# A change to a kernel

A Trainium2 kernel in raw Bass. Each change is traced through the code before it is run; then its result is given, and at the end why.

## The inputs

From the reference program:

~~~python
D_MODEL = 1024
BATCH = 1
SEQ = 256
DEPTH = 2
HEAD_DIM = 64
SCALE = HEAD_DIM ** -0.5
ROPE_THETA = 10000.0
NORM_EPS = 1e-5
BAND = 128
A_HEADS = 8
A_KV_HEADS = 2
A_GROUP = A_HEADS // A_KV_HEADS
CMP_BLOCK = 32
CMP_STRIDE = 16
CMP_HIDDEN = 256
SEL_BLOCK = 64
SEL_TOPK = 16
NSA_WINDOW = 512
NSA_QBLOCK = 64
N_BRANCH = 3
B_HEADS = 8
B_KV_HEADS = 2
B_GROUP = B_HEADS // B_KV_HEADS
B_WINDOW = 128
C_HEADS = 16
C_PATTERNS = ((128, 1), (512, 4), (2048, 16))
A_Q = A_HEADS * HEAD_DIM
A_KV = A_KV_HEADS * HEAD_DIM
A_GATES = A_HEADS * N_BRANCH
B_Q = B_HEADS * HEAD_DIM
B_KV = B_KV_HEADS * HEAD_DIM
EVEN_IN = A_Q + 6 * A_KV + A_GATES + B_Q + 2 * B_KV
EVEN_MIX = A_Q + B_Q
ODD_IN = 3 * C_HEADS * HEAD_DIM
ODD_MIX = C_HEADS * HEAD_DIM
FFN_HIDDEN = -(-8 * D_MODEL // (3 * 256)) * 256
N_EVEN = (DEPTH + 1) // 2
N_ODD = DEPTH // 2
D_HEAD = 64
GRID_W = 64
Q_BLOCK = 128
RMS_EPS = 1e-6
H_A = D_MODEL // (2 * D_HEAD)
WIN_R = 8
WIN_C = 16
H_B = D_MODEL // (2 * D_HEAD)
def setup_inputs(seed=0):
    out = dict(first_inputs(seed))
    for name, value in second_inputs(seed + 1).items():
        if name != "x":
            out[name + "_2"] = value
    return out
def setup_inputs(seed=0):
    import zlib
    import numpy as np
    out = dict(_drawn_inputs(seed))
    spreads = {}
    factors = {'attn_norm': 4.511,
     'final_norm': 2.747,
     'cmp_pe_k': 8.0,
     'cmp_pe_v': 7.512,
     'sinks': 6.771,
     'gq_a_2': 6.423,
     'gk_a_2': 6.609,
     'rpb_a_2': 3.394,
     'gq_b_2': 8.0,
     'gk_b_2': 8.0,
     'g_cq_2': 8.0,
     'g_ckv_2': 5.942,
     'gq_c_2': 8.0,
     'gk_c_2': 8.0,
     'gq_d_2': 13.576,
     'lam_q1_2': 36.768,
     'lam_k1_2': 64.0,
     'lam_q2_2': 2.699,
     'lam_k2_2': 37.957,
     'gk_d_2': 4.001,
     'g_sub_d_2': 8.0}
    for name, (base, spread) in spreads.items():
        noise = np.random.default_rng([zlib.crc32(name.encode()), seed]).standard_normal(out[name].shape)
        drawn = base * np.exp(spread * noise) if base else spread * noise
        out[name] = __import__('jax').numpy.asarray(drawn.astype(out[name].dtype))
    for name, factor in factors.items():
        out[name] = (out[name] * factor).astype(out[name].dtype)
    return out
~~~

## The kernel

This version passes the check below. Parts that the changes do not touch are left out, as marked.

~~~python
import numpy as np
import concourse.bass as bass
from concourse import mybir
from contextlib import ExitStack
F32 = mybir.dt.float32
F32R = mybir.dt.float32r
BF16 = mybir.dt.bfloat16
ALU = mybir.AluOpType
ACT = mybir.ActivationFunctionType
AX = mybir.AxisListType
P = 128
T = 256
NT = T // P
D = 1024
KT = D // P
HD = 64
SCALE = HD ** -0.5
FFN = 2816
FT = FFN // P
# ... lines 20 to 39 left out
def stream():
# ... lines 41 to 45 left out
    def projection(name, which=None):
        tok, feat = COLS[name]
        for c, (_, w) in enumerate(tok + feat):
            if which is None or c in which:
                chunk(name, c, KT, w)
    def ffn(layer):
        for c in range(FT // 2):
            chunk(f"gu{layer}", c, KT, 512)
        for c in range(FT):
            chunk(f"down{layer}", c, 1, D)
# ... lines 56 to 71 left out
    chunk("w_out_o_2", 0, KT, 512, first=4)
    chunk("w_out_o_2", 1, KT, 512)
    return out
UNITS = stream()
FIRST, LAST = {}, {}
# ... lines 77 to 92 left out
BANK.update({DENSE["w_in_e"] + c: bank for c, bank in enumerate((2, 0, 2, 2, 2))})
BANK.update({DENSE["w_qkv_o"] + c: bank for c, bank in enumerate((2, 0, 2, 2, 2, 2))})
for _name in OUTS:
    BANK[DENSE[_name]], BANK[DENSE[_name] + 1] = 2, 0
BANK.update({DENSE["w_in_e_2"] + c: bank for c, bank in enumerate((0, 2, 0, 2, 2))})
for _name, _banks in [("w_in_o_2", (0, 2, 0)), ("w_cq_b_2", (2, 0)), ("w_ckv_b_2", (2, 0)), ("w_in_o_2b", (2,)),
                      ("gate_o", (2, 2)), ("gate_e", (2, 2))]:
    BANK.update({DENSE[_name] + c: bank for c, bank in enumerate(_banks)})
# ... lines 101 to 290 left out
def net(nc, a, out):
    ctx = ExitStack()
    sems = {}
    def sem(name):
        if name not in sems:
            sems[name] = ctx.enter_context(nc.semaphore(name))
        return sems[name]
    BASE = 16896
    cursor = [BASE]
    def place(name, shape, dtype=F32, at=None):
        size = 2 if dtype == BF16 else 4
        for n in shape[1:]:
            size *= n
        where = cursor[0] if at is None else at
        t = nc.alloc_sbuf_tensor_at(name, shape, dtype, offset=where)
        if at is None:
# ... lines 307 to 314 stand in the diff
    w_lo = place("w_lo", [P, RING, UNIT], F32R, at=w_at)
    table = place("table", [P, TABLE_COLS])
    gains = place("gains", [P, GAIN_COLS])
    gtab_at = cursor[0]
    gtab = place("gtab", [P, NT, 4, HD])
    w2 = place("w2", [P, 2, 192], at=gtab_at)
    gb = place("gb", [P, D])
    negm = place("negm", [P, 72, 2])
    den = place("den", [P, 72, 2])
    fac = place("fac", [P, 72, 2])
    small = place("small", [P, 736])
    pe_sb = place("pe_sb", [P, 2, 16])
    gsub = place("gsub", [P, 1])
    phase_at = cursor[0]
    z = place("z", [P, 6656])
    hA = place("hA", [P, NT, D])
    tmp = place("tmp", [P, 1536])
    extra = place("extra", [P, 3584])
    reg = place("reg", [P, 24, T])
    mixed_hi = place("mixed_hi", [P, KT, T], F32R, at=cursor[0] - 8 * 4 * T)
    mixed_lo = place("mixed_lo", [P, KT, T], F32R, at=cursor[0] - 24 * 4 * T - 4 * 3584)
    prob_at = cursor[0]
    prob = place("prob", [P, 4, 512])
    probT = place("probT", [P, 4, 512])
    assert cursor[0] <= 229368, cursor[0]
    hid_hi = place("hid_hi", [P, FT, T], F32R, at=phase_at)
# ... lines 341 to 350 stand in the diff
    rt = lambda n, w: tab(n).rearrange("p (t s d) -> p t s d", t=NT, s=2, d=w)
    rope, rope_q, rope_ax = rt("rope", HD), rt("rope_q", HD), rt("rope_ax", HD)
    rope_mla, rope_part = rt("rope_mla", 32), rt("rope_part", 16)
    cmask = tab("cmask").rearrange("p (t c) -> p t c", t=NT)
    masks = tab("masks").rearrange("p (m c) -> p m c", m=3)
    gain = lambda n: gains[:, GAIN[n][0]:GAIN[n][0] + GAIN[n][1]]
    sinks = gain("sinks")
    zw = lambda w: z[:, 0:NT * w].rearrange("p (t n) -> p t n", t=NT)
    z0, z1, z2, z3 = zw(2072), zw(3072), zw(2304), zw(1952)
    gT = z[:, 4608:6656].rearrange("p (k t) -> p k t", k=KT)
# ... lines 361 to 399 left out
    H1, KC, VC = OB + 1, 0, 64
# ... lines 401 to 405 left out
        return 0 if k == 4 else NORM_ORDER[k] * NORM_EVENTS[what]
    slot_full = [sem(f"slot_full_{s}") for s in range(RING)]
    hi_ready, lo_ready = sem("hi_ready"), sem("lo_ready")
    gates_ready = sem("gates_ready")
    units_used = sem("units_used")
    acc_free = [sem("acc_free_0"), sem("acc_free_1")]
    t_filled = sem("t_filled")
    t_drained = [sem("t_drained_even"), sem("t_drained_odd")]
    t_hi = sem("t_hi")
    scores_ready, max_ready, exp_ready = sem("scores_ready"), sem("max_ready"), sem("exp_ready")
# ... lines 416 to 421 stand in the diff
        s = w_raw[:, n % RING, 0:ks * w].rearrange("p (k n) -> p k n", k=ks)
        rows = slice(k0 * P, (k0 + ks) * P)
        if name[:2] == "gu":
            src = a["w_gate_up"][int(name[2])][rows].rearrange("(k p) n -> p k n", p=P)
            return [(s[:, :, 256 * g:256 * g + 256], src[:, :, g * FFN + c * 256:g * FFN + c * 256 + 256])
                    for g in range(2)]
        if name[:4] == "down":
            return [(s, a["w_down"][int(name[4])][c * P:c * P + P].rearrange("(k p) n -> p k n", p=P))]
        src = a[name][0][rows].rearrange("(k p) n -> p k n", p=P)
# ... lines 431 to 457 left out
        w, buf, lo = {"qp": (P, z0, 0), "qr": (P, hA, 0), "bq": (P, z0, 1304), "q": (P, z1, 0), "k": (P, z1, 1024),
                      "qa": (P, z2, 0), "ka": (P, z2, 512), "qb": (P, z2, 1536), "qd": (P, z3, 416),
                      "kd": (P, z3, 928), "qc": (MLA_D, lo_q, 0), "kc": (MLA_D, hA, 0)}[kind]
        return buf[:, t, lo + i * w:lo + (i + 1) * w]
    def pair_row(stage, kind, h):
        lo = HD * (h % 2)
        return reg[lo:lo + HD, BLOCK[stage][kind, h // 2], :]
    def dup_row(stage, kind, h, like):
        lo = HD * (like % 2)
# ... lines 467 to 474 left out
    def instances(stage):
        out = []
        if stage == "attn0":
            for q, br, odd in ((q, br, odd) for q, br in BRANCHES_0 for odd in range(2)):
                    h = 2 * q + odd
                    kk, vlo = (("ks", 896), ("kw", 1152))[br]
                    out.append(dict(q=pair_row("prep0", "qr", h), k=dup_row("prep0", kk, h // 4, h),
                                    bias=mask_rows(0), v=(z0, vlo + HD * (h // 4), HD), causal=True, half=h % 2,
                                    pair=h // 2, first=br == 0, last=False, gate=(h, br + 1)))
# ... lines 484 to 531 left out
    def mix_halves(stage):
        return (mixed_hi, mixed_lo) if stage == "attn1" else (hT_hi, hT_lo)
# ... lines 534 to 575 left out
        lo = 1024 if stage == "attn2" else 0
# ... lines 577 to 586 left out
    def _(sp):
        for t in range(NT):
            sp.dma_start(x[:, t, :], a["x"][0, t * P:(t + 1) * P, :]).then_inc(sem(f"x{t}_in"), 16)
        for n in range(len(UNITS)):
            if n >= RING:
                sp.wait_ge(units_used, n - RING + 1)
# ... lines 593 to 601 left out
    def _(pool):
# ... lines 603 to 661 left out
        for what, at in POOL_2:
# ... lines 663 to 671 left out
        for what, *at in POOL_3:
# ... lines 673 to 680 left out
            elif what == "ODG":
                pool.wait_ge(gates_ready, 1)
                pool.wait_ge(mix_hi, PAIR0["attn3"] + 4)
                g.tensor_tensor(odp, odp, gT[:, 4:8, :].rearrange("p (f h) t -> p f (h t)", f=2), ALU.mult)\
                 .then_inc(sem("od_gated"), 1)
    @block.scalar
    def _(act):
        n = nc.scalar
        split_to = [0]
        def split(upto):
            for u in range(split_to[0], min(upto, len(UNITS))):
                if UNITS[u][0] in WHOLE:
                    continue
                act.wait_ge(slot_full[u % RING], LANDED[u])
                if u >= RING:
                    act.wait_ge(units_used, u - RING + 1)
# ... lines 697 to 711 left out
        def high(k, t):
            for q in range(2):
                f = FILL[f"norm{k}", 2 * t + q]
                act.wait_ge(t_filled, f + 1)
                n.activation(norm_dst(hT_hi, 2 * t + q), ps[:, TB + f % 2, :].rearrange("p (b t) -> p b t", b=4),
# ... lines 717 to 723 left out
        def norm_down(layer, k):
            for t in range(NT):
                for c in range(2):
                    square(k, t, c, acc_free[t], DENSE[f"down{layer}"] + c + 1)
# ... lines 728 to 736 left out
        def take(name, c, dst, dense=None, done=None):
            d = DENSE[name] + c if dense is None else dense
            act.wait_ge(units_used, done)
            lo, w = dst[1:]
            n.activation(dst[0][:, 0, lo:lo + w], ps[:, BANK[d], 0:w], ACT.Copy).then_inc(acc_free[0], 1)
        def chunk(name, c, buf):
            done = LAST[name, c]
            split(done + AHEAD)
            take(name, c, (buf, *COLS[name][0][c]), done=done)
        def ffn(layer):
            split(LAST[f"gu{layer}", 0] + AHEAD)
            for t in range(NT):
                g = layer * FT + t
                if t:
                    act.wait_ge(units_used, LAST[f"gu{layer}", 0])
                else:
# ... lines 753 to 759 stand in the diff
                    act.wait_ge(t_filled, f + 1)
                    n.activation(hid_hi[:, 0:2, :].rearrange("p j t -> p (j t)"), ps[:, TB + f % 2, :], ACT.Copy)\
                     .then_inc(sem("first_hid_hi"), 1)
                g = layer * FT + j
# ... lines 764 to 775 stand in the diff
                split(LAST[f"down{layer}", j] + AHEAD)
        def mix_high(stage, e):
            p = inst_pair(stage, e)
            if stage in ("attn0", "attn1"):
                act.wait_ge(pv_done, INST0[stage] + e + 1)
                src = ps[:, OB + p % 2, 0:T]
            elif stage == "attn3" and p - PAIR0[stage] < 4:
                k = p - PAIR0[stage]
                act.wait_ge(pv_done, INST0[stage] + e + 1)
                n.activation(od[:, k, :], ps[:, OB + p % 2, 0:T], ACT.Copy)
                n.activation(od_sq_pair[:, k, :], ps[:, OB + p % 2, 0:T], ACT.Square).then_inc(mix_hi, 1)
# ... lines 787 to 804 left out
        take("w_in_e", 1, (z0, *COLS["w_in_e"][0][1]), done=LAST["w_in_e", 1])
# ... lines 806 to 844 left out
        def heads_0():
            for what, *at in ACT_0:
                if what == "hi":
                    split(unit_0(*at) + 1)
                elif what == "take":
                    take("w_in_e", at[0], (z0, *COLS["w_in_e"][0][at[0]]), done=LAST["w_in_e", at[0]])
# ... lines 851 to 861 left out
                elif what == "H1":
                    act.wait_ge(units_used, LAST["cmp_v_w1", 0])
# ... lines 864 to 877 left out
                elif what == "MH":
                    if at[0] == 0:
                        act.wait_ge(units_used, LAST["w_in_e", 4])
# ... lines 881 to 889 left out
        def heads_1():
            for what, *at in ACT_1:
                if what == "hi":
                    split(unit_1(*at) + 1)
                elif what == "take":
                    take("w_qkv_o", at[0], (z1, *COLS["w_qkv_o"][0][at[0]]), done=LAST["w_qkv_o", at[0]])
# ... lines 896 to 948 left out
        def sum_out(k):
# ... lines 950 to 952 left out
            n.activation(osum[:, k, :], ps[:, OB + p % 2, 0:T], ACT.Copy).then_inc(sem("sums_out"), 1)
        def heads_2():
            for what, *at in ACT_2:
                if what == "hi":
                    split(unit_2(*at) + 1)
                elif what == "take":
                    take("w_in_e_2", at[0], (z2, *COLS["w_in_e_2"][0][at[0]]), done=LAST["w_in_e_2", at[0]])
# ... lines 960 to 969 left out
                elif what == "gt":
                    act.wait_ge(units_used, LAST["w_in_e_2", at[0]])
# ... lines 972 to 974 left out
                elif what == "SILU":
# ... lines 976 to 978 left out
                    n.activation(every, every, ACT.Silu).then_inc(sem("gates2_ready"), 1)
# ... lines 980 to 985 left out
        def take_3(c):
            act.wait_ge(units_used, LAST[CHUNK_3[c]] if c else LAST["w_in_o_2", 0])
# ... lines 988 to 1005 left out
        def heads_3():
            for what, *at in ACT_3:
# ... lines 1008 to 1032 left out
                elif what == "gt":
                    c = at[0] - 6
                    act.wait_ge(units_used, LAST[CHUNK_3[at[0]]])
                    n.activation(gT[:, 4 * c:4 * c + 2, :].rearrange("p b t -> p (b t)"),
                                 ps[:, BANK[DENSE["gate_o"]], :], ACT.Copy).then_inc(acc_free[0], 1)
                elif what == "SILU":
# ... lines 1039 to 1041 left out
                    n.activation(every, every, ACT.Silu).then_inc(gates_ready, 1)
                elif what == "OH":
                    hf = at[0]
                    act.wait_ge(sem("od_normed"), hf + 1)
                    n.activation(hT_hi[:, 4 + 2 * hf:6 + 2 * hf, :].rearrange("p h t -> p (h t)"), odp[:, hf, :],
# ... lines 1047 to 1052 left out
    def _(dve):
# ... lines 1054 to 1060 left out
        def signal(ins, name, k=1):
            ins.then_inc(sem(name), 1)
            dve.wait_ge(sem(name), k)
        def split(upto):
            for u in range(split_to[0], min(upto, len(UNITS))):
                if UNITS[u][0] in WHOLE:
                    continue
# ... lines 1068 to 1072 left out
        def stats(k, t, eps, pieces):
            dve.wait_ge(norm_sem("ss", k), norm_at("ss", k) + pieces)
            v.scalar_tensor_tensor(out=ms[:, t:t + 1], in0=ss[:, 2 * t:2 * t + 1], scalar=eps,
                                   in1=ss[:, 2 * t + 1:2 * t + 2], op0=ALU.add, op1=ALU.add)\
             .then_inc(norm_sem("ms", k), 1)
        def scale(k, t, q, dst=None, g=None):
# ... lines 1079 to 1082 left out
            v.scalar_tensor_tensor(out=(hA if dst is None else dst)[:, t, cols], in0=x[:, t, cols],
                                   scalar=rstd[:, t:t + 1], in1=(gb if g is None else g)[:, cols],
                                   op0=ALU.mult, op1=ALU.mult).then_inc(norm_sem("h", k), 1)
        def low(k, fill):
            f = FILL[f"norm{k}", fill]
            dve.wait_ge(t_hi, NORM_HI[f"norm{k}"] + fill + 1)
            v.tensor_tensor(norm_dst(hT_lo, fill), ps[:, TB + f % 2, :].rearrange("p (b t) -> p b t", b=4),
                            norm_dst(hT_hi, fill).bitcast(F32), ALU.subtract).then_inc(t_drained[f % 2], 1)
# ... lines 1091 to 1112 left out
        def take(d, buf, lo, w, done):
            dve.wait_ge(units_used, done)
            v.tensor_copy(buf[:, 1, lo:lo + w], ps[:, BANK[d] + 1, 0:w]).then_inc(acc_free[1], 1)
        def chunk(name, c, buf):
            done = LAST[name, c]
            split(done + AHEAD)
            take(DENSE[name] + c, buf, *COLS[name][0][c], done)
            wait_taken(name, c + 1)
        def add(name, t, c):
            d = DENSE[name] + c
            cols = slice(c * 512, c * 512 + 512)
            v.tensor_tensor(x[:, t, cols], x[:, t, cols], ps[:, BANK[d] + t, :], ALU.add)\
# ... lines 1125 to 1127 left out
        def add_down(layer, t):
            name = f"down{layer}"
            if t == 0:
                dve.wait_ge(sem("down_first"), layer + 1)
            else:
                dve.wait_ge(units_used, LAST[name, FT - 1])
            add(name, t, 0)
            add(name, t, 1)
            added(name, t)
        def rotate(src, dst_list, rt_, H, half):
# ... lines 1138 to 1140 left out
            v.tensor_tensor(t_[:, :, :, 0:half], src[:, :, :, half:2 * half],
                            bc(sin[:, :, 0:half].unsqueeze(2), sh), ALU.mult)
            link(v.tensor_tensor(t_[:, :, :, half:2 * half], src[:, :, :, 0:half],
                                 bc(sin[:, :, half:2 * half].unsqueeze(2), sh), ALU.mult))
            first = dst_list[0]
            link(v.tensor_tensor(first, src, bc(cos.unsqueeze(2), [P, NT, H, 2 * half]), ALU.mult))
            for dst in reversed(dst_list):
                link(v.tensor_tensor(dst, first, t_, ALU.add))
        def ffn(layer):
            f = FILL[f"hidden{layer}", 0]
            for j in range(FT):
                g = layer * FT + j
                if j % 2 == 0:
                    split(LAST[f"gu{layer}", j // 2] + AHEAD)
                if j == 2:
                    dve.wait_ge(t_filled, f + 1)
                if j == 4:
                    dve.wait_ge(sem("first_hid_hi"), layer + 1)
# ... lines 1159 to 1169 stand in the diff
            for j in range(FT):
                split(LAST[f"down{layer}", j] + AHEAD)
        def masked(stage, j):
            i, it = INST0[stage] + j, INST[stage][j]
            dve.wait_ge(scores_ready, i + 1)
            if j >= 4:
                dve.wait_ge(t_filled, FILL[stage, j - 4] + 1)
            if stage == "attn2":
                dve.wait_ge(sem("bias_ready"), j + 1)
            for t in range(NT):
# ... lines 1180 to 1184 left out
                ins = v.tensor_tensor_reduce(out=out_, in0=in_, in1=it["bias"](t), scale=-1.0, scalar=-4.0 * NEG,
                                             op0=ALU.add, op1=ALU.min, accum_out=negm[:, i, t:t + 1])
            return ins
        def maximum(stage, j):
            i, it = INST0[stage] + j, INST[stage][j]
            dve.wait_ge(scores_ready, i + 1)
            if it["bias"] is None:
                logits = ps[:, score_bank(i), :].rearrange("p (t k) -> p t k", t=2)
                v.tensor_reduce(out=negm[:, i, :], in_=logits, axis=AX.X, op=ALU.max, negate=True)\
# ... lines 1194 to 1223 left out
        def mix_product(stage, e):
            p = inst_pair(stage, e)
            src = ps[:, OB + p % 2, 0:T]
# ... lines 1227 to 1234 left out
            v.tensor_tensor(product_of(stage, p), src, gT[:, mix_tile(stage, p), :], ALU.mult).then_inc(mix_prod, 1)
        def mix_low(stage, e):
# ... lines 1237 to 1239 left out
            src = product_of(stage, p) if gated(stage, e) else ps[:, OB + p % 2, 0:T]
# ... lines 1241 to 1262 left out
        def blocks_0(s):
# ... lines 1264 to 1266 left out
            for u in range(2):
                for l2 in range(2):
# ... lines 1269 to 1271 left out
                    ins = v.tensor_tensor(bt[pr, s, :, u * CMP:(u + 1) * CMP], src,
                                          bc(pe_sb[pr, s, :].unsqueeze(2), [64, 16, CMP]), ALU.add)
            ins.then_inc(sem("blocks"), 1)
        def gates_0():
            dve.wait_ge(sem("gains_in"), 16)
            link(v.tensor_scalar(nsink, sinks, -1.0, None, ALU.mult))
            dve.wait_ge(sem("gate_exp"), 1)
            link(v.tensor_scalar(small[:, 200:248], small[:, 200:248], 1.0, None, ALU.add))
            link(v.reciprocal(small[:, 200:248], small[:, 200:248]))
        def sigmoid_0():
# ... lines 1282 to 1284 left out
            link(v.tensor_scalar(sig, sig, 1.0, None, ALU.add))
            link(v.reciprocal(sig, sig))
            src, sg = (b.rearrange("p (f s n) -> p f s n", f=2, s=2) for b in (ps[:, TB + f % 2, 0:128], sig))
            v.tensor_tensor(h1k[:, :, :], src[:, :, 0, 0:2 * CMP], sg[:, :, 0, 0:2 * CMP], ALU.mult)
            for k in range(2):
                a_, b_ = (w_[:, k, 1, 0:2 * CMP].rearrange("p (u c) -> p u c", u=2) for w_ in (src, sg))
                ins = v.tensor_tensor(h1v[:, k, :, :, 0:CMP], bc(a_.unsqueeze(2), [P, 2, 4, CMP]),
                                      bc(b_.unsqueeze(2), [P, 2, 4, CMP]), ALU.mult)
# ... lines 1293 to 1302 left out
        def maximum_0(p, h):
# ... lines 1304 to 1308 left out
            elif h:
# ... lines 1310 to 1313 left out
                v.tensor_tensor(esink[:, k:k + 2, :], negm[:, i:i + 2, :],
                                bc(sinks[:, k:k + 2].unsqueeze(2), [P, 2, 2]), ALU.add).then_inc(sem("sink_shift"), 1)
        def factors(stage, p):
# ... lines 1317 to 1319 left out
            if "sink" in it:
                k = it["sink"]
                dve.wait_ge(sem("esink"), k // 2 + 1)
                link(v.tensor_tensor(den[:, two, :], den[:, two, :], esink[:, k:k + 2, :], ALU.add))
            link(v.reciprocal(fac[:, two, :], den[:, two, :]))
            if "gate" in it:
                k, br = it["gate"]
                link(v.tensor_tensor(fac[:, two, :], fac[:, two, :],
                                     gates[:, :, k:k + 2, br].rearrange("p t h -> p h t"), ALU.mult))
        def scaled(stage, p, h):
# ... lines 1330 to 1332 left out
            if INST[stage][2 * p + h].get("lam"):
                link(v.tensor_tensor(fac[:, k, :], fac[:, k, :], bc(lam[:, 2:3], [P, 2]), ALU.mult))
            if h and INST[stage][2 * p].get("diff"):
                dve.wait_ge(probs_ready, k)
                for t in range(NT):
                    row = slice(T * t, T * t + T)
                    ins = v.scalar_tensor_tensor(out=prob[:, k % 4, row], in0=prob[:, k % 4, row],
                                                 scalar=fac[:, k, t:t + 1], in1=prob[:, (k - 1) % 4, row],
                                                 op0=ALU.mult, op1=ALU.add)
# ... lines 1342 to 1344 left out
            v.tensor_scalar(prob[:, k % 4, 0:w], prob[:, k % 4, 0:w], fac[:, k, 0:1], None, ALU.mult)
            v.tensor_scalar(prob[:, k % 4, 256:512], prob[:, k % 4, 256:512], fac[:, k, 1:2], None, ALU.mult)\
             .then_inc(probs_ready, 1)
        ce = cexp.rearrange("p (g c) -> p g c", c=CMP)
        def compressed_scores():
            cs = cexp.rearrange("p (u t h o c) -> p u t h o c", u=2, t=2, h=2, o=2)
            for odd in range(2):
# ... lines 1352 to 1354 left out
                for u in range(2):
                    ins = v.tensor_tensor(cs[:, u, :, :, odd, :], sc[:, u, :, :, 0:CMP],
                                          bc(cmask[:, :, 0:CMP].unsqueeze(2), [P, 2, 2, CMP]), ALU.add)
# ... lines 1358 to 1360 left out
            link(v.tensor_reduce(out=cm, in_=ce, axis=AX.X, op=ALU.max))
            link(v.tensor_scalar(cm, cm, NEG / 2, None, ALU.max))
            signal(v.tensor_tensor(ce, ce, bc(cm.unsqueeze(2), [P, 16, CMP]), ALU.subtract), "cmp_shift")
        def compressed_probs():
            dve.wait_ge(sem("cmp_exp"), 1)
            link(v.tensor_reduce(out=cden, in_=ce, axis=AX.X, op=ALU.add))
            link(v.tensor_scalar(cden, cden, 1e-30, None, ALU.max))
            link(v.reciprocal(cfac, cden))
            for u in range(2):
                ins = v.tensor_tensor(cfac[:, 8 * u:8 * u + 8].rearrange("p (t h) -> p t h", t=2),
                                      cfac[:, 8 * u:8 * u + 8].rearrange("p (t h) -> p t h", t=2),
                                      gates[:, :, 4 * u:4 * u + 4, 0], ALU.mult)
            link(ins)
            signal(v.tensor_tensor(pcmp.rearrange("p u t h c -> p (u t h) c")[:, :, 0:CMP], ce,
                                   bc(cfac.unsqueeze(2), [P, 16, CMP]), ALU.mult), "pcmp")
# ... lines 1376 to 1408 left out
        def projection_out(name, index, k, eps):
            split(LAST[name, 1] + AHEAD)
            dve.wait_ge(units_used, LAST[name, 0])
            for t in range(NT):
                add(name, t, 0)
            dve.wait_ge(sem("out_first"), index)
            add(name, 0, 1)
# ... lines 1416 to 1420 left out
            dve.wait_ge(units_used, LAST[name, 1])
            add(name, 1, 1)
# ... lines 1423 to 1459 left out
        def head_scale(name, at, H, w, src, g=None):
# ... lines 1461 to 1518 left out
        def heads_2():
            for what, *at in DVE_2:
# ... lines 1521 to 1543 left out
                elif what == "gt":
                    dve.wait_ge(units_used, LAST["w_in_e_2", at[0]])
# ... lines 1546 to 1555 left out
        def lora_stats():
            for t in range(NT):
                dve.wait_ge(acc_free[t], DENSE["w_in_o_2"] + 1)
            for t in range(NT):
                for k, (lo, w) in enumerate(((0, 256), (256, 128))):
                    link(v.tensor_tensor_reduce(out=tmp[:, 0:w], in0=z3[:, t, lo:lo + w], in1=z3[:, t, lo:lo + w],
                                                scale=1.0 / w, scalar=0.0, op0=ALU.mult, op1=ALU.add,
                                                accum_out=lora_ss[:, 2 * t + k:2 * t + k + 1]))
            signal(v.tensor_scalar(lora_ss, lora_ss, EPS_2, None, ALU.add), "lora_ms")
        def lora_scale():
            dve.wait_ge(sem("lora_rstd"), 1)
            for t in range(NT):
                for k, (lo, w, gn) in enumerate(((0, 256, "g_cq_2"), (256, 128, "g_ckv_2"))):
                    ins = v.scalar_tensor_tensor(out=z3[:, t, lo:lo + w], in0=z3[:, t, lo:lo + w],
                                                 scalar=lora_rs[:, 2 * t + k:2 * t + k + 1], in1=gain(gn),
                                                 op0=ALU.mult, op1=ALU.mult)
            signal(ins, "lora_ready")
        def lambda_dots():
            for k in range(2):
                link(v.tensor_tensor_reduce(out=tmp[:, 0:HD], in0=gain(f"lam_q{k + 1}_2"), in1=gain(f"lam_k{k + 1}_2"),
                                            scale=1.0, scalar=0.0, op0=ALU.mult, op1=ALU.add,
                                            accum_out=ldot[:, k:k + 1]))
            dve.sem_inc(sem("lam_dots"), 1)
        def lambda_out():
            dve.wait_ge(sem("lam_exp"), 1)
            link(v.tensor_tensor(lam[:, 3:4], lam[:, 1:2], lam[:, 0:1], ALU.subtract))
            link(v.tensor_scalar(lam[:, 2:3], lam[:, 3:4], -LAM_INIT, None, ALU.add))
        def gains_3():
            link(v.tensor_scalar(gain("gq_c_2"), gain("gq_c_2"), float(MLA_D) ** -0.5, None, ALU.mult))
            link(v.tensor_scalar(gain("gq_d_2"), gain("gq_d_2"), SCALE, None, ALU.mult))
            link(v.tensor_scalar(gsub[:, :], gsub[:, :], 1.0 - LAM_INIT, None, ALU.mult))
# ... lines 1587 to 1600 left out
        def gain_3(name):
            src = heads_of(name)
            for t in range(NT):
                ins = v.tensor_tensor(src[:, t], src[:, t], bc(gain(f"g{name[0]}_c_2").unsqueeze(1), [P, 8, MLA_D]),
                                      ALU.mult)
# ... lines 1606 to 1617 left out
        def heads_3():
            for what, *at in DVE_3:
# ... lines 1620 to 1655 left out
                elif what == "gt":
                    c = at[0] - 6
                    dve.wait_ge(units_used, LAST[CHUNK_3[at[0]]])
                    v.tensor_copy(gT[:, 4 * c + 2:4 * c + 4, :].rearrange("p b t -> p (b t)"),
                                  ps[:, BANK[DENSE["gate_o"]] + 1, :]).then_inc(acc_free[1], 1)
                elif what == "ODMS":
                    dve.wait_ge(sem("od_sum"), 1)
                    v.tensor_scalar(od_rstd, ps[:, SUM, 0:8], 1.0 / P, EPS_2, ALU.mult, ALU.add)\
                     .then_inc(sem("od_ms"), 1)
                elif what == "DG":
                    dve.wait_ge(sem("od_rstd"), 1)
                    for k in range(8):
                        ins = v.tensor_scalar(od_sq[:, k // 4, P * (k % 4):P * (k % 4) + P], ident, od_rstd[:, k:k + 1],
                                              None, ALU.mult)
                    ins.then_inc(sem("od_diag"), 1)
                elif what == "ON":
# ... lines 1672 to 1674 left out
                    v.scalar_tensor_tensor(out=odp[:, hf, :], in0=odp[:, hf, :], scalar=gsub[:, 0:1],
                                           in1=ps[:, OF[hf], :], op0=ALU.mult, op1=ALU.mult)\
                     .then_inc(sem("od_normed"), 1)
                elif what == "OL":
                    hf = at[0]
                    dve.wait_ge(sem("od_hi"), hf + 1)
                    hi_, lo_ = (b[:, 4 + 2 * hf:6 + 2 * hf, :].rearrange("p h t -> p (h t)") for b in (hT_hi, hT_lo))
# ... lines 1682 to 1689 left out
    def _(pe):
# ... lines 1691 to 1715 left out
        def tile_ready(k, t, kk):
            if kk in (0, 4):
                drained(FILL[f"norm{k}", 2 * t + kk // 4])
        def product(o, lhs, rhs, start, stop):
            m.matmul(o, lhs[1], rhs[0], start=start, stop=False)
            m.matmul(o, lhs[0], rhs[0], start=False, stop=False)
            return m.matmul(o, lhs[0], rhs[1], start=False, stop=stop)
        def chunk(name, c, dense, lhs=(hT_hi, hT_lo), tiles=KT, ready=None):
            for n in range(LAST[name, c] - FIRST[name, c]):
                unit(name, c, dense, n, lhs, tiles, ready)
        def unit(name, c, dense, n, lhs=(hT_hi, hT_lo), tiles=KT, ready=None):
# ... lines 1727 to 1729 left out
            wh, wl = halves(u)
            for t in range(NT):
                if n == 0 and dense >= 2:
                    pe.wait_ge(acc_free[t], taken_before(dense))
                for k in range(ks):
                    kk = k0 + k
                    if ready and t == 0:
                        ready(kk)
                    l = tuple(b[:, kk, t * P:(t + 1) * P] for b in lhs)
                    ins = product(ps[:, BANK[dense] + t, 0:w], l, (wh[:, k, :], wl[:, k, :]),
                                  n == 0 and k == 0, u == LAST[name, c] - 1 and k == ks - 1)
            ins.then_inc(units_used, 1)
        def first_chunk(name, k):
            d = DENSE[name]
            for t in range(NT):
                if d >= 2:
                    pe.wait_ge(acc_free[t], taken_before(d))
                for u in range(FIRST[name, 0], LAST[name, 0]):
# ... lines 1748 to 1751 left out
                    wh, wl = halves(u)
                    for i in range(ks):
                        kk = k0 + i
                        tile_ready(k, t, kk)
                        l = tuple(b[:, kk, t * P:(t + 1) * P] for b in (hT_hi, hT_lo))
                        ins = product(ps[:, BANK[d] + t, 0:w], l, (wh[:, i, :], wl[:, i, :]), kk == 0, kk == KT - 1)
                    if t:
                        ins.then_inc(units_used, 1)
        def wide_unit(name, widths, dense, lhs, tiles, k):
            u = FIRST[name, 0] + k
            pe.wait_ge(lo_ready, SPLIT[u])
            kk = UNITS[u][2]
            wh, wl = halves(u)
            for c, (lo, w) in enumerate(widths):
                d = dense + c
                for t in range(NT):
                    if kk == 0:
                        pe.wait_ge(acc_free[t], taken_before(d))
                    l = tuple(b[:, kk, t * P:(t + 1) * P] for b in lhs)
                    ins = product(ps[:, BANK[d] + t, 0:w], l, (wh[:, 0, lo:lo + w], wl[:, 0, lo:lo + w]),
                                  kk == 0, kk == tiles - 1)
            ins.then_inc(units_used, 1)
        def gate_unit(name, c, dense, k):
# ... lines 1775 to 1780 left out
            wh, wl = halves(u)
            for b in range(4):
                o = ps[:, BANK[dense] + b // 2, T * (b % 2):T * (b % 2) + T]
                cols = slice(b * P, b * P + P)
                for i in range(ks):
                    kk = k0 + i
                    m.matmul(o, wl[:, i, cols], hT_hi[:, kk, :], start=kk == 0 and b % 2 == 0, stop=False,
                             skip_group_check=True)
                    m.matmul(o, wh[:, i, cols], hT_hi[:, kk, :], start=False, stop=False, skip_group_check=True)
                    ins = m.matmul(o, wh[:, i, cols], hT_lo[:, kk, :], start=False, stop=kk == KT - 1,
                                   skip_group_check=True)
            ins.then_inc(units_used, 1)
        def ffn(layer):
            for t in range(NT):
                g = layer * FT + t
                for u in range(FIRST[f"gu{layer}", 0], LAST[f"gu{layer}", 0]):
                    if t == 0 and u == LAST[f"gu{layer}", 0] - 1:
                        norm_tile(1 + 2 * layer, 1)
                    pe.wait_ge(lo_ready, SPLIT[u])
                    wh, wl = halves(u)
                    for i in range(2):
# ... lines 1802 to 1808 stand in the diff
                    ins.then_inc(even_up, 1)
            f = FILL[f"hidden{layer}", 0]
            for c in range(1, FT // 2):
# ... lines 1812 to 1829 stand in the diff
                        ins.then_inc(even_up, 1)
                    if j == 2:
                        pe.wait_ge(hid32_ready, layer * FT + 2)
                        open_fill(f)
                        for b in range(2):
                            for t in range(NT):
                                ins = m.transpose(ps[:, TB + f % 2, b * T + t * P:b * T + t * P + P],
                                                  hid32[:, t, b * P:(b + 1) * P], ident)
                        ins.then_inc(t_filled, 1)
            d = DENSE[f"down{layer}"]
            def down(j, t):
                u = FIRST[f"down{layer}", j]
                pe.wait_ge(lo_ready, SPLIT[u])
                if j < 2:
                    drained(f)
                else:
                    pe.wait_ge(hid_ready, layer * (FT - 2) + j - 1)
                wh, wl = halves(u)
# ... lines 1848 to 1854 stand in the diff
                                  j == 0, j == FT - 1)
                return ins
            for j in range(FT - TAIL):
                for t in range(NT):
                    ins = down(j, t)
                ins.then_inc(units_used, 1)
            for j in range(FT - TAIL, FT):
                ins = down(j, 0)
            ins.then_inc(sem("down_first"), 1)
            for j in range(FT - TAIL, FT):
                if j == FT - 1 and layer == 0:
                    norm_tile(2, 0)
                down(j, 1).then_inc(units_used, 1)
# ... lines 1868 to 1881 left out
        def weighted(stage, j0):
# ... lines 1883 to 1892 left out
            for kt in range(NT):
                for j in used:
# ... lines 1895 to 1899 left out
                    ins = m.matmul(ps[rows, OB + p % 2, cols], buf[:, kt, lo:lo + w], probT[:, i % 4, src],
                                   start=it["first"] and kt == 0, stop=it["last"] and kt == NT - 1,
                                   skip_group_check=True)
# ... lines 1903 to 1917 left out
        def heads_1():
            for what, *at in PE_1:
                if what == "unit":
                    unit("w_qkv_o", at[0], DENSE["w_qkv_o"] + at[0], at[1])
                elif what == "out":
                    for kk in range(2 * at[1], 2 * at[1] + 2):
                        pe.wait_ge(mix_lo, lows(PAIR0["attn1"] + kk))
# ... lines 1925 to 1952 left out
        def hidden_units(k):
# ... lines 1954 to 1964 left out
            ins.then_inc(units_used, 2)
# ... lines 1966 to 2008 left out
        def compressed_weighted(q):
            emptied(FILL["KV", 0])
            emptied(FILL["CT", 0])
            m.matmul(ps[:, OB + q % 2, 0:T], vbd[:, q // 2, P * (q % 2):P * (q % 2) + P], pcT[:, q // 2, :],
                     start=False, stop=True, skip_group_check=True).then_inc(sem("cmp_pv"), 1)
        def heads_0():
            for what, *at in PE_0:
                if what == "unit":
                    unit("w_in_e", at[0], DENSE["w_in_e"] + at[0], at[1])
                elif what == "out":
                    for kk in range(2 * at[1], 2 * at[1] + 2):
                        pe.wait_ge(mix_lo, lows(PAIR0["attn0"] + kk))
# ... lines 2021 to 2058 left out
        def project_out(name, stage, norm=None):
            def ready(kk):
                pe.wait_ge(mix_lo, lows(PAIR0[stage] + kk))
# ... lines 2062 to 2064 left out
            for t in range(NT):
                pe.wait_ge(acc_free[t], taken_before(d))
                for u in range(FIRST[name, 1], LAST[name, 1]):
                    pe.wait_ge(lo_ready, SPLIT[u])
                    wh, wl = halves(u)
                    for k in range(2):
                        if t and u == LAST[name, 1] - 1 and k == 1 and norm is not None:
                            norm_tile(norm, 0)
                        kk = UNITS[u][2] + k
                        l = tuple(b[:, kk, t * P:(t + 1) * P] for b in mix_halves(stage))
                        ins = product(ps[:, BANK[d] + t, :], l, (wh[:, k, :], wl[:, k, :]), kk == 0, kk == KT - 1)
                    if t:
                        ins.then_inc(units_used, 1)
# ... lines 2078 to 2088 left out
        def heads_2():
            for what, *at in PE_2:
# ... lines 2091 to 2094 left out
                elif what == "out":
                    for kk in range(2 * at[1], 2 * at[1] + 2):
                        pe.wait_ge(mix_lo, lows(PAIR0["attn2"] + kk))
# ... lines 2098 to 2199 left out
def tables():
# ... lines 2201 to 2215 left out
    parts = {
# ... lines 2217 to 2243 left out
~~~

## The check

Each version is built for the chip and then run in the instruction-level simulator with its race detector on. The run must end, and the outputs must be finite and agree with the reference within bounds. A version can fail by a data race, a semaphore race, a deadlock, NaN or inf, wrong values, a read of memory that it has not written, or a refusal by the build. The simulator fills memory that was never written with NaN and refuses most reads of bytes that still belong to an earlier tile.

## Change 1, to the kernel above

~~~diff
--- before.py
+++ after.py
@@ -307,8 +307,8 @@
             cursor[0] = where + (size + 31) // 32 * 32
         return t
     x = place("x", [P, NT, D])
-    hT_hi = place("hT_hi", [P, KT, T], F32R)
-    hT_lo = place("hT_lo", [P, KT, T], F32R)
+    hT_both = place("hT", [P, 2, KT, T], F32R)
+    hT_hi, hT_lo = hT_both[:, 0, :, :], hT_both[:, 1, :, :]
     w_hi = place("w_hi", [P, RING, UNIT], F32R)
     w_at = cursor[0]
     w_raw = place("w_raw", [P, RING, UNIT])
@@ -341,10 +341,12 @@
     hid_lo = place("hid_lo", [P, FT, T], F32R, at=phase_at + 4 * FT * T)
     silu_g = place("silu_g", [P, 2, T], at=phase_at + 8 * FT * T)
     hid32 = place("hid32", [P, 2, T], at=phase_at + 8 * FT * T + 2048)
+    gu_sum = place("gu_sum", [P, 2, 2, T], at=phase_at + 8 * FT * T + 4096)
     lr_hi = place("lr_hi", [P, 4, T], F32R, at=prob_at)
     lr_lo = place("lr_lo", [P, 4, T], F32R, at=prob_at + 4096)
     ps = ctx.enter_context(nc.psum_tensor("ps", [P, 8, 512], F32))
     TB, OB, SUM = 4, 6, 3
+    GU_BANKS = (2, OB, 0)
     OF = (SUM, 2)
     tab = lambda n: table[:, TAB[n][0]:TAB[n][0] + TAB[n][1]]
     ident = tab("ident")
@@ -416,6 +418,7 @@
     probs_ready, pv_done = sem("probs_ready"), sem("pv_done")
     mix_prod, mix_hi, mix_lo = sem("mix_prod"), sem("mix_hi"), sem("mix_lo")
     even_up, silu_ready, hid_ready = sem("even_up"), sem("silu_ready"), sem("hid_ready")
+    gu_summed = sem("gu_summed")
     hid32_ready, hid_hi_ready = sem("hid32_ready"), sem("hid_hi_ready")
     def unit_parts(n):
         name, c, k0, ks, w = UNITS[n]
@@ -753,7 +756,7 @@
                     act.wait_ge(even_up, layer * FT // 2 + 1)
                 if g >= 2:
                     act.wait_ge(hid32_ready, g - 1)
-                n.activation(silu_g[:, t, :], ps[:, g % 4, 0:T], ACT.Silu).then_inc(silu_ready, 1)
+                n.activation(silu_g[:, t, :], ps[:, t, 0:T], ACT.Silu).then_inc(silu_ready, 1)
             f = FILL[f"hidden{layer}", 0]
             for j in range(2, FT):
                 if j == 4:
@@ -764,12 +767,8 @@
                 done = LAST[f"gu{layer}", j // 2]
                 if j % 2 == 0:
                     split(done + AHEAD)
-                    act.wait_ge(even_up, layer * FT // 2 + j // 2 + 1)
-                else:
-                    act.wait_ge(units_used, done)
-                if g >= 2:
-                    act.wait_ge(hid32_ready, g - 1)
-                n.activation(silu_g[:, g % 2, :], ps[:, g % 4, 0:T], ACT.Silu).then_inc(silu_ready, 1)
+                act.wait_ge(gu_summed, layer * (FT - 2) + j - 1)
+                n.activation(silu_g[:, g % 2, :], gu_sum[:, g % 2, 0, :], ACT.Silu).then_inc(silu_ready, 1)
                 act.wait_ge(hid32_ready, g + 1)
                 n.activation(hid_hi[:, j, :], hid32[:, g % 2, :], ACT.Copy).then_inc(hid_hi_ready, 1)
             for j in range(FT):
@@ -1159,11 +1158,21 @@
                     v.tensor_tensor(hid_lo[:, 0:2, :].rearrange("p j t -> p (j t)"), ps[:, TB + f % 2, :],
                                     hid_hi[:, 0:2, :].rearrange("p j t -> p (j t)").bitcast(F32), ALU.subtract)\
                      .then_inc(t_drained[f % 2], 1)
+                if j < 2:
+                    dve.wait_ge(silu_ready, g + 1)
+                    v.tensor_tensor(hid32[:, j, :], silu_g[:, j, :], ps[:, j, T:2 * T], ALU.mult)\
+                     .then_inc(hid32_ready, 1)
+                    continue
+                if j % 2:
+                    dve.wait_ge(units_used, LAST[f"gu{layer}", j // 2])
+                else:
+                    dve.wait_ge(even_up, layer * FT // 2 + j // 2 + 1)
+                bank = GU_BANKS[(j - 2) % 3]
+                parts = ps[:, bank:bank + 2, :].rearrange("p g (s t) -> p g t s", s=2)
+                v.tensor_reduce(out=gu_sum[:, g % 2, :, :], in_=parts, axis=AX.X, op=ALU.add).then_inc(gu_summed, 1)
                 dve.wait_ge(silu_ready, g + 1)
-                v.tensor_tensor(hid32[:, g % 2, :], silu_g[:, g % 2, :], ps[:, g % 4, T:2 * T], ALU.mult)\
+                v.tensor_tensor(hid32[:, g % 2, :], silu_g[:, g % 2, :], gu_sum[:, g % 2, 1, :], ALU.mult)\
                  .then_inc(hid32_ready, 1)
-                if j < 2:
-                    continue
                 dve.wait_ge(hid_hi_ready, g + 1 - 2 * (layer + 1))
                 v.tensor_tensor(hid_lo[:, j, :], hid32[:, g % 2, :], hid_hi[:, j, :].bitcast(F32), ALU.subtract)\
                  .then_inc(hid_ready, 1)
@@ -1802,7 +1811,7 @@
                         kk = UNITS[u][2] + i
                         tile_ready(1 + 2 * layer, t, kk)
                         l = tuple(b[:, kk, t * P:(t + 1) * P] for b in (hT_hi, hT_lo))
-                        ins = product(ps[:, g % 4, :], l, (wh[:, i, :], wl[:, i, :]), kk == 0, kk == KT - 1)
+                        ins = product(ps[:, t, :], l, (wh[:, i, :], wl[:, i, :]), kk == 0, kk == KT - 1)
                     if t:
                         ins.then_inc(units_used, 1)
                 if t == 0:
@@ -1812,18 +1821,20 @@
                 first, last = FIRST[f"gu{layer}", c], LAST[f"gu{layer}", c]
                 pe.wait_ge(lo_ready, SPLIT[last - 1])
                 for j in (2 * c, 2 * c + 1):
-                    g = layer * FT + j
-                    if j >= 4:
-                        pe.wait_ge(hid32_ready, g - 3)
+                    if j >= 5:
+                        pe.wait_ge(gu_summed, layer * (FT - 2) + j - 4)
                     for gate in range(2):
+                        bank = GU_BANKS[(j - 2) % 3] + gate
+                        both = ps[:, bank, :].rearrange("p (s t) -> p s t", s=2)
+                        lo = 256 * gate + P * (j % 2)
                         for u in range(first, last):
                             wh, wl = halves(u)
-                            lo = 256 * gate + P * (j % 2)
                             for k in range(2):
                                 kk = UNITS[u][2] + k
-                                ins = product(ps[:, g % 4, T * gate:T * gate + T],
-                                              (wh[:, k, lo:lo + P], wl[:, k, lo:lo + P]),
-                                              (hT_hi[:, kk, :], hT_lo[:, kk, :]), kk == 0, kk == KT - 1)
+                                m.matmul(both, wh[:, k, lo:lo + P], hT_both[:, :, kk, :], start=kk == 0, stop=False,
+                                         skip_group_check=True)
+                                ins = m.matmul(ps[:, bank, 0:T], wl[:, k, lo:lo + P], hT_hi[:, kk, :], start=False,
+                                               stop=kk == KT - 1, skip_group_check=True)
                             if gate and j % 2:
                                 ins.then_inc(units_used, 1)
                     if j % 2 == 0:
@@ -1848,7 +1859,8 @@
                 for half in range(2):
                     if j == 0:
                         bank = BANK[d + half] + t
-                        pe.wait_ge(hid32_ready, max(g for g in range((layer + 1) * FT) if g % 4 == bank) + 1)
+                        last_tile = max(i for i in range(2, FT) if GU_BANKS[(i - 2) % 3] == bank - t)
+                        pe.wait_ge(gu_summed, layer * (FT - 2) + last_tile - 1)
                     cols = slice(half * 512, half * 512 + 512)
                     l = tuple(b[:, j, t * P:(t + 1) * P] for b in (hid_hi, hid_lo))
                     ins = product(ps[:, BANK[d + half] + t, :], l, (wh[:, 0, cols], wl[:, 0, cols]),
~~~

### Trace

1. Hunks in order.
   - `hT_hi`, `hT_lo` become slices of one `hT_both` [P,2,KT,T].
   - `gu_sum` [P,2,2,T] is placed at phase_at + 8·FT·T + 4096, and `GU_BANKS = (2, 6, 0)` is added.
   - Semaphore `gu_summed` is added.
   - ACT: tiles 0 and 1 read bank t. Later tiles wait `gu_summed` and read `gu_sum`; the `even_up`, `units_used` and `hid32_ready, g - 1` waits go.
   - DVE: tiles 0 and 1 multiply from bank j. Later tiles reduce two banks into `gu_sum`, then multiply from it.
   - PE first chunk uses bank t. Later tiles use a bank pair, a 512-wide matmul plus a 256-wide one, and a `gu_summed` wait from j = 5.
   - PE `down`: the wait moves to `gu_summed`.

2. Space. The two old hT tensors took 8·256·4 = 8192 bytes each, and the joint one takes 16384, so every later offset is unchanged. Relative to phase_at, `silu_g` is at 45056..47104, `hid32` at 47104..49152 and `gu_sum` at 49152..53248. `extra` covers 40960..55296, so `gu_sum` is inside it. `mixed_lo` starts at `extra` and ends at 49152, so it does not touch `gu_sum`. Other views of `extra` are in lines left out. Uses by attention before and after the FFN are separated from it by the projection and the down product, as for `hid32`.

3. Arithmetic. The old product was wl·hi + wh·hi + wh·lo. The wide matmul puts wh·hi in columns 0:256 and wh·lo in 256:512; the narrow one adds wl·hi to 0:256. The sum of the halves is the same. Start is set on the wide matmul at kk = 0, which writes the whole 2 KiB bank. The narrow one has no start and finds its bits set. Gate and up parts sit in different banks, so one group's start does not clear the other's bits.

4. Is the missing stop on columns 256:512 a fault? The Trainium skill's PSUM page says last_mm has no observable effect. Both matmuls carry `skip_group_check=True`. The builder's own handling is not printed, so a small doubt remains.

5. Operands. The moving operand is [P,2,256] with step 2048 elements, 512 columns in all, and the output is one bank. The reduce input `"p g (s t) -> p g t s"` has free dims 2, 256, 2, reduced over the innermost; the output is [P,2,256] fp32 in SBUF. It is a single PSUM input on VectorE. The multiply now has both inputs in SBUF, full partitions from 0, so the quadrants agree.

6. Bank schedule: j=2 → 2,3; j=3 → 6,7; j=4 → 0,1; j=5 → 2,3; j=20 → 2,3; j=21 → 6,7. Reduce of tile i brings `gu_summed` to layer·20 + i − 1. PE at j waits layer·20 + j − 4, which is tile j − 3: j=5 waits 1 (tile 2), j=12 waits 8 (tile 9), j=21 waits 17 (tile 18). Each is the previous owner of the pair.

7. Is j=4 unguarded? It writes banks 0 and 1, which held tiles 0 and 1, and has no wait of its own. PE has passed, at j == 2, `pe.wait_ge(hid32_ready, layer * FT + 2)`. Those two multiplies are the last bank reads, and each waited for ACT through `silu_ready`. That line orders j=4.

8. Banks 2,3 at j=2 and banks 0,1 at the first chunk: their former contents are output-projection sums read by DVE `add`. The norm of each token tile needs those adds, and PE takes it through `tile_ready`. In layer 1 tile 0 now uses bank 0 instead of 2. Its old content for t=0 was consumed by `add(name, 0, 1)` before that norm, and bank 1 likewise for t=1.

9. Banks 6,7 at j=3: attention outputs were there. The projection waits `mix_lo` for all eight pairs, and `mix_low` reads those banks after the ACT copy. Norm fills use banks 4 and 5. After the FFN, `down` at j=21 waits `hid_ready` of tile 21, later than its reduce, so the next attention cannot overtake the reads.

10. `down` entry. The printed BANK values are 0 and 2, so bank − t is 0 or 2. Last tiles are 19 for bank 0 (17 % 3 = 2) and 20 for bank 2 (18 % 3 = 0). Waits are layer·20 + 18 and + 19, and match step 6. The generator is never empty for these. Tile 21 is in 6,7, which `down` does not write.

11. ACT's lost waits. Silu at j=2 overwrites `silu_g[:, 0]`, read by DVE's tile 0 multiply. Before its tile 2 reduce, DVE waits `t_filled, f + 1`, whose transposes follow PE's `hid32_ready` wait, so `gu_summed` = 1 carries that completion. At j=3, ACT has waited `hid32_ready, g + 1` of tile 2. The lost `even_up` and `units_used` waits moved to DVE with the same counts: j=2 waits layer·11 + 2, and odd j waits LAST of its chunk.

12. `gu_sum` hazards. The DVE multiply reads it after `silu_ready, g + 1`, which ACT posts only after `gu_summed`. So the same-engine read-after-write has a semaphore path. Reuse two tiles later follows `hid_hi_ready` of the old tile, which followed its multiply and silu. Bytes are written before the first read.

13. Deadlock? DVE j=2 needs PE's transposes, which need hid32 of tiles 0 and 1: available. DVE j=4 needs `first_hid_hi`, which ACT posts before its `gu_summed` wait. `split(done + AHEAD)` at j = 2c could need units of the next chunk, and PE at 2c+3 would wait for tile 2c. RING and AHEAD are not printed. But `projection_out` runs `split(LAST[name, 1] + AHEAD)` before work that PE's last unit of that chunk needs (`norm_tile`), so AHEAD < RING. Then at most units through tile 2c+1 are needed, and that tile waits only for 2c−2. No cycle follows.

14. Names: `g` was dropped from PE's inner loop, and the printed remainder does not use it. `hT_hi` is now an access pattern that is sliced, rearranged and bitcast, operations already applied to `z0` and others.

15. Weighing. No printed line yields a failure. The riskiest new access is tile 4 into banks 0,1, ordered by `pe.wait_ge(hid32_ready, layer * FT + 2)`. Residual doubts are hidden views of `extra` and the unstopped half bank. The forecast is a pass.

Verdict before the run: it passes the check (chance of passing: 83 in 100).

### Result

The version passed the check.

## Why change 1 passed

A near version read memory that it had not written, or went out of bounds:

~~~text
RuntimeError: Attempt to read data for sbuf tensor hT_both_52 (id: 9) accessed memory that's potentially conflicting with
  - hT_hi_50 (line 305, 
~~~

From that version to this one:

~~~diff
--- before.py
+++ after.py
@@ -308,8 +308,6 @@
         return t
     x = place("x", [P, NT, D])
-    hT_at = cursor[0]
-    hT_hi = place("hT_hi", [P, KT, T], F32R)
-    hT_lo = place("hT_lo", [P, KT, T], F32R)
-    hT_both = place("hT_both", [P, 2, KT, T], F32R, at=hT_at)
+    hT_both = place("hT", [P, 2, KT, T], F32R)
+    hT_hi, hT_lo = hT_both[:, 0, :, :], hT_both[:, 1, :, :]
     w_hi = place("w_hi", [P, RING, UNIT], F32R)
     w_at = cursor[0]
~~~

The weakest place is the wide matmul's moving operand, `hT_both[:, :, kk, :]`, which reads both halves in one access. The norm writes those bytes through `hT_hi` and `hT_lo`. In the passing version `hT_hi, hT_lo = hT_both[:, 0, :, :], hT_both[:, 1, :, :]` makes both names slices of one placed tensor, so writer and reader share a tensor. The size agrees: 2·8·256·4 = 16384 bytes, equal to two tensors of 8192.

The near version placed `hT_hi` and `hT_lo` separately, then laid `hT_both` over them with `at=hT_at`. The addresses were the same, but nothing wrote under the name `hT_both`. Its message says a read for `hT_both_52` touched memory conflicting with `hT_hi_50`. The reader is likely that wide matmul, since the message as printed names no instruction. The deciding rule comes from the message and the stated check: most reads of bytes last written through one tensor are refused when made through another tensor placed over it. Whether the overlay would harm a chip is not run.

Other placed overlays, such as `hid_hi` over the phase area, are written under their own name before they are read. For the reused PSUM pair 0,1 at j=4, PE has already passed `pe.wait_ge(hid32_ready, layer * FT + 2)`.

The trace in hindsight. The forecast was right. Steps 6, 7 and 10 decided the bank reuse, and their counts recompute: j=12 waits 8 (tile 9), and the last tiles are 19 and 20, so layer·20 + 18 and + 19. Steps 1, 2 and 14 saw the slices and the equal 16384 bytes, but none asked whether a separately named overlay would have been refused.

Step 13's "so AHEAD < RING" is inferred from the order of `projection_out` and `norm_tile` in a kernel that passes; neither value is printed, and part of DVE's `split` and the body of `norm_tile` are left out. Step 10's "The printed BANK values are 0 and 2" leans on left-out lines for the down product. Steps 2 and 9 also rest on left-out lines. The pass settles for the simulator the doubts on the missing stop and on views of `extra`.

To carry over. When a change makes one instruction read two buffers as a single operand, check that the writers reach those bytes through slices of that same tensor, not through separate tensors placed at the same address.
